# A change to a kernel

A Trainium2 kernel in Tile for eight cores. Each change is traced through the code before it is run; then its result is given, and at the end why.

## The inputs

From the reference program:

~~~python
D_MODEL = 1024
BATCH = 1
SEQ = 1024
DEPTH = 2
HEAD_DIM = 64
N_DIFF_HEADS = 6
DIFF_QK_DIM = HEAD_DIM // 2
N_GQA_HEADS = 6
N_GQA_KV_HEADS = 2
GQA_GROUP = N_GQA_HEADS // N_GQA_KV_HEADS
N_MEM_HEADS = 4
N_MEM = 256
GRID_W = 64
Q_BLOCK = 128
ROPE_THETA = 10000.0
NORM_EPS = 1e-6
DIFF_W = N_DIFF_HEADS * HEAD_DIM
GQA_W = N_GQA_HEADS * HEAD_DIM
GQA_KV_W = N_GQA_KV_HEADS * HEAD_DIM
MEM_W = N_MEM_HEADS * HEAD_DIM
D_MIX = DIFF_W + GQA_W + MEM_W
IN_SIZES = [DIFF_W, DIFF_W, DIFF_W, DIFF_W, GQA_W, GQA_KV_W, GQA_KV_W, GQA_W, MEM_W, MEM_W]
D_IN = sum(IN_SIZES)
IN_OFFSETS = [int(v) for v in np.cumsum(IN_SIZES)[:-1]]
kernel_name = "hybrid_diffattn_axialgqa_memxattn_encoder"
_drawn_inputs = setup_float32
def setup_float32(seed: int = 0) -> dict:
    key = jax.random.key(0)
    ks = jax.random.split(key, 14)
    f32 = jnp.float32
    n = jax.random.normal
    return {
        "x": n(ks[0], (BATCH, SEQ, D_MODEL), f32),
        "mem": n(ks[1], (BATCH, N_MEM, D_MODEL), f32),
        "pre_norm": 1.0 + 0.02 * n(ks[2], (DEPTH, D_MODEL), f32),
        "w_in": n(ks[3], (DEPTH, D_MODEL, D_IN), f32) * D_MODEL ** -0.5,
        "diff_lambda": 0.1 * n(ks[4], (DEPTH, 4, DIFF_QK_DIM), f32),
        "diff_subln": 1.0 + 0.02 * n(ks[5], (DEPTH, HEAD_DIM), f32),
        "gqa_q_norm": 1.0 + 0.02 * n(ks[6], (DEPTH, HEAD_DIM), f32),
        "gqa_k_norm": 1.0 + 0.02 * n(ks[7], (DEPTH, HEAD_DIM), f32),
        "mem_norm": 1.0 + 0.02 * n(ks[8], (DEPTH, D_MODEL), f32),
        "w_mem_kv": n(ks[9], (DEPTH, D_MODEL, 2 * MEM_W), f32) * D_MODEL ** -0.5,
        "w_out": n(ks[10], (DEPTH, D_MIX, D_MODEL), f32) * D_MIX ** -0.5,
        "post_norm": 1.0 + 0.02 * n(ks[11], (DEPTH, D_MODEL), f32),
    }
def setup_float32(seed=0):
    import zlib
    import numpy as np
    out = dict(_drawn_inputs(seed))
    spreads = {}
    factors = {'gqa_q_norm': 8.0,
     'gqa_k_norm': 8.0,
     'mem_norm': 8.0,
     'diff_lambda': 4.883,
     'diff_subln': 8.0}
    for name, (base, spread) in spreads.items():
        noise = np.random.default_rng([zlib.crc32(name.encode()), seed]).standard_normal(out[name].shape)
        drawn = base * np.exp(spread * noise) if base else spread * noise
        out[name] = __import__('jax').numpy.asarray(drawn.astype(out[name].dtype))
    for name, factor in factors.items():
        out[name] = (out[name] * factor).astype(out[name].dtype)
    return out
def setup_inputs():
    return {k: jnp.asarray(v).astype(jnp.bfloat16) for k, v in setup_float32(0).items()}
~~~

## The kernel

This version passes the check below.

~~~python
import math
from contextlib import ExitStack
import numpy as np
import concourse.bass as bass
from concourse import mybir
F32 = mybir.dt.float32
BF = mybir.dt.bfloat16
FP16 = mybir.dt.float16
AF = mybir.ActivationFunctionType
ALU = mybir.AluOpType
AX = mybir.AxisListType
GROUPS = [list(range(8))]
EPS = 1e-6
DW = 384 + 390
GW = 256 + 130
MW = 260
BIG, TINY = 1e30, 1e-20
def input_shard_spec():
    every = ("core_a", "core_b", "hbm")
    return {
        "x": (None, every, None),
        "mem_norm": ("core_a", None),
        "w_mem_kv": ("core_a", None, ("core_b", "hbm")),
    }
def _tables():
    t = np.arange(1024)
    inv = 10000.0 ** (-np.arange(0, 32, 2, dtype=np.float64) / 32)
    def cs(pos):
        a = pos[:, None] * inv[None, :]
        return np.cos(a), np.sin(a)
    lc, ls = cs(t)
    rc, rs = cs(t // 64)
    cc, s_c = cs(t % 64)
    iskey = ((t // 128) % 4 < 2).astype(np.float64)[:, None]
    out = np.concatenate([lc, lc, -ls, ls, rc, rc, cc, cc, -rs, rs, -s_c, s_c, iskey, 1.0 - iskey], axis=1)
    return np.ascontiguousarray(out.astype(np.float32))
def kernel(tc, ins, outs):
    nc = tc.nc
    out = outs[0]
    V, S, P, T = nc.vector, nc.scalar, nc.gpsimd, nc.tensor
    def bc(ap, axis, n):
        a = ap.unsqueeze(axis)
        shape = list(a.shape)
        shape[axis] = n
        return a.to_broadcast(shape)
    table = nc.inline_tensor(_tables(), name="rope_table")
    eyes = nc.inline_tensor(np.eye(128, dtype=np.float16), name="eye_table")
    with ExitStack() as es:
        cp = es.enter_context(tc.sbuf_pool(name="consts", bufs=1))
        wp = es.enter_context(tc.sbuf_pool(name="weights", bufs=1))
        sb = es.enter_context(tc.sbuf_pool(name="work", bufs=2))
        pp = es.enter_context(tc.psum_pool(name="psum", bufs=1))
        ET = mybir.EngineType
        es.enter_context(tc.manual_schedule(engines={ET.PE, ET.Activation, ET.DVE, ET.SP}))
        def ps_s(dt=F32):
            return pp.tile([128, 512 if dt == F32 else 1024], dt, tag="s", bufs=3, name="ps_s")
        def ps_st():
            return pp.tile([128, 2, 512], F32, tag="st", bufs=2, name="ps_st")
        def ps_pv():
            return pp.tile([128, 512], F32, tag="pv", bufs=1, name="ps_pv")
        x0 = cp.tile([128, 1024], BF, name="x0")
        nc.sync.dma_start(out=x0[:], in_=ins["x"][0, :, :])
        ident = cp.tile([128, 128], FP16, name="ident")
        nc.scalar.dma_start(out=ident[:], in_=eyes[:, :])
        gpre_r = cp.tile([16, 128], BF, name="gpre_r")
        nc.scalar.dma_start(out=gpre_r[:], in_=ins["pre_norm"][:, :].rearrange("l (k p) -> (l k) p", p=128))
        pid = nc.gpsimd.partition_id()
        rope = cp.tile([128, 194], F32, name="rope")
        P.dma_start(out=rope[:], in_=table[bass.ds(pid * 128, 128), :])
        srcs = [ins["w_in"][l, :, :].rearrange("(k p) c -> p k c", p=128) for l in range(2)]
        cols = {
            "dk": (384, 768),
            "dv": (768, 1152),
            "dq": (0, 384),
            "g": (1920, 2176),
            "gq": (1536, 1920),
            "m": (2560, 3072),
            "dg": (1152, 1536),
            "gg": (2176, 2560),
        }
        def load_w(l, nm):
            lo, hi = cols[nm]
            t = wp.tile([128, 8, hi - lo], BF, tag="w" + nm, name="w" + nm)
            nc.sync.dma_start(out=t[:], in_=srcs[l][:, :, lo:hi])
            ws[l][nm] = t
        def load_wout(l):
            t = wp.tile([128, 8, 1024], BF, tag="wout", name="wout")
            nc.sync.dma_start(out=t[:], in_=ins["w_out"][l, :, :].rearrange("(k p) c -> p k c", p=128))
            wout.append(t)
        ws = [{}, {}]
        wout = []
        for nm in ("dk", "dv", "dq"):
            load_w(0, nm)
        gmem_r = cp.tile([8, 128], BF, name="gmem_r")
        nc.scalar.dma_start(out=gmem_r[:], in_=ins["mem_norm"][0, :].rearrange("(k p) -> k p", p=128))
        gkn = cp.tile([128, 2, 64], BF, name="gkn")
        nc.scalar.dma_start(out=gkn[:], in_=ins["gqa_k_norm"][:, :].partition_broadcast(128))
        gqn = cp.tile([128, 2, 64], BF, name="gqn")
        nc.scalar.dma_start(out=gqn[:], in_=ins["gqa_q_norm"][:, :].partition_broadcast(128))
        sln = cp.tile([128, 2, 64], BF, name="sln")
        nc.scalar.dma_start(out=sln[:], in_=ins["diff_subln"][:, :].partition_broadcast(128))
        dlm = cp.tile([128, 2, 4, 32], BF, name="dlm")
        nc.scalar.dma_start(out=dlm[:], in_=ins["diff_lambda"][:, :, :].partition_broadcast(128))
        load_w(0, "g")
        memt = cp.tile([128, 2, 1024], BF, name="memt")
        nc.sync.dma_start(out=memt[:], in_=ins["mem"][0, :, :].rearrange("(t p) d -> p t d", p=128))
        wmem = cp.tile([128, 8, 128], BF, name="wmem")
        gpost = cp.tile([128, 2, 1024], BF, name="gpost")
        gate_scr = cp.tile([1, 4], FP16, name="gate_scr")
        def hold_loads(src):
            nc.sync.dma_start(out=gate_scr[0:1, 0:2], in_=src)
        mhalf = cp.tile([128, 8], F32, name="mhalf")
        P.memset(mhalf[:], -0.5)
        pd_ = cp.tile([128, DW], FP16, name="pd_")
        pg_ = cp.tile([128, GW], FP16, name="pg_")
        P.memset(pd_[:, 384:], 1.0)
        qbd = cp.tile([128, 3, 4, 128], FP16, name="qbd")
        V.memset(qbd[:], 0.0)
        identb = cp.tile([128, 128], BF, name="identb")
        V.tensor_copy(identb[:], ident[:])
        def rsqrt(ss, n, scale, tag):
            a = sb.tile([128, n], F32, tag=tag + "a", name=tag + "a")
            P.tensor_scalar(a[:], ss, scale, EPS, ALU.mult, ALU.add)
            r = sb.tile([128, n], F32, tag=tag + "r", name=tag + "r")
            P.tensor_tensor(r[:], a[:], mhalf[:, :n], ALU.pow)
            return r
        gT = cp.tile([128, 16], F32, name="gT")
        pt = ps_s(BF)
        T.transpose(pt[:, :16], gpre_r[:], identb[:16, :16])
        V.tensor_copy(gT[:], pt[:, :16])
        lcos = cp.tile([128, 32], FP16, name="lcos")
        lsin = cp.tile([128, 32], FP16, name="lsin")
        acos = rope[:, 64:128]
        asin = rope[:, 128:192]
        ident32 = cp.tile([128, 128], F32, name="ident32")
        ones16 = cp.tile([128, 128], FP16, name="ones16")
        ones32 = cp.tile([1, 128], F32, name="ones32")
        qg = cp.tile([128, 6, 128], FP16, name="qg")
        qm = cp.tile([128, 2, 2, 128], FP16, name="qm")
        pm = cp.tile([128, MW], FP16, name="pm")
        vm = cp.tile([128, MW], FP16, name="vm")
        subg = cp.tile([128, 2, 64], F32, name="subg")
        neglam = cp.tile([128, 2], F32, name="neglam")
        def axial_tables(g, l, scale, nm):
            c = cp.tile([128, 64], FP16, name=f"c_{nm}{l}")
            s = cp.tile([128, 64], FP16, name=f"s_{nm}{l}")
            gf = cp.tile([128, 64], F32, name=f"g_{nm}{l}")
            P.tensor_scalar(gf[:], g[:, l, :], scale, 0.0, ALU.mult, ALU.add)
            P.tensor_tensor(c[:], acos, gf[:], ALU.mult)
            s4 = s[:].rearrange("p (b t d) -> p b t d", b=2, t=2)
            a4 = asin.rearrange("p (b t d) -> p b t d", b=2, t=2)
            g4 = gf[:].rearrange("p (b t d) -> p b t d", b=2, t=2)
            P.tensor_tensor(s4[:, :, 0, :], a4[:, :, 0, :], g4[:, :, 1, :], ALU.mult)
            P.tensor_tensor(s4[:, :, 1, :], a4[:, :, 1, :], g4[:, :, 0, :], ALU.mult)
            return c, s
        big = cp.tile([128, 8 * (DW + GW)], FP16, name="big")
        dall = big[:, 0 : 8 * DW].rearrange("p (r f) -> p r f", r=8)
        gall = big[:, 8 * DW :].rearrange("p (r f) -> p r f", r=8)
        mall = cp.tile([128, 8, MW], FP16, name="mall")
        junk = cp.tile([128, 1024], FP16, name="junk")
        def gather(dst, src):
            with tc.collective(replica_groups=GROUPS, shared_outs=[dst], sems=1) as c:
                inc = c.remote_dma_broadcast_einops(dst, src, remote_sem=c.sems[0], repeat="R p f -> S p R f")
                c.wait_inc(c.sems[0], inc, acquire=[dst])
        def proj(hT, w):
            p = ps_s()
            n = w.shape[2]
            for k in range(8):
                T.matmul(p[:, 0:n], lhsT=hT[:, k, :], rhs=w[:, k, :], start=(k == 0), stop=(k == 7))
            return p
        def rope_lin(xs, nb, o):
            x4 = xs.rearrange("p (b t d) -> p b t d", b=nb, t=2)
            t1 = sb.tile([128, nb, 32], FP16, tag="r1", name="r1")
            t2 = sb.tile([128, nb, 2, 16], FP16, tag="r2", name="r2")
            V.tensor_tensor(t1[:], xs.rearrange("p (b d) -> p b d", b=nb), bc(lcos[:], 1, nb), ALU.mult)
            V.tensor_tensor(t2[:, :, 0, :], x4[:, :, 1, :], bc(lsin[:, 0:16], 1, nb), ALU.mult)
            V.tensor_tensor(t2[:, :, 1, :], x4[:, :, 0, :], bc(lsin[:, 16:32], 1, nb), ALU.mult)
            V.tensor_tensor(o, t1[:].rearrange("p b d -> p (b d)"), t2[:].rearrange("p b t d -> p (b t d)"), ALU.add)
        def rope_axial_a(xs, nh, tab, tag):
            c, s = tab
            sq = sb.tile([128, nh, 64], F32, tag="sq", name="sq")
            x3 = xs.rearrange("p (h d) -> p h d", h=nh)
            V.tensor_tensor(sq[:], x3, x3, ALU.mult)
            ss = sb.tile([128, nh], F32, tag="hss", name="hss")
            V.tensor_reduce(ss[:], sq[:], AX.X, ALU.add)
            r = rsqrt(ss[:], nh, 1.0 / 64, "h" + tag)
            t1 = sb.tile([128, nh, 64], FP16, tag="r1", name="r1")
            t2 = sb.tile([128, nh, 2, 2, 16], FP16, tag="r2", name="r2")
            x5 = xs.rearrange("p (h b t d) -> p h b t d", h=nh, b=2, t=2)
            s4 = s[:].rearrange("p (b t d) -> p b t d", b=2, t=2)
            V.tensor_tensor(t1[:], x3, bc(c[:], 1, nh), ALU.mult)
            for t in range(2):
                V.tensor_tensor(t2[:, :, :, t, :], x5[:, :, :, 1 - t, :], bc(s4[:, :, t, :], 1, nh), ALU.mult)
            t3 = sb.tile([128, nh, 64], FP16, tag="r3", name="r3")
            V.tensor_tensor(t3[:], t1[:], t2[:].rearrange("p h b t d -> p h (b t d)"), ALU.add)
            return t3, r
        def rope_axial_b(tr, o):
            V.tensor_tensor(o, tr[0][:], bc(tr[1][:], 2, 64), ALU.mult)
        def flip(src, cuts, dt=FP16):
            p = ps_s(dt)
            for i, (lo, hi) in enumerate(cuts):
                T.transpose(p[0 : hi - lo, i * 128 : (i + 1) * 128], src[:, lo:hi], ident[:])
            return p
        G128 = [(i * 128, (i + 1) * 128) for i in range(4)]
        G64 = [(i * 64, (i + 1) * 64) for i in range(6)]
        hm = cp.tile([128, 2, 8, 128], FP16, name="hm")
        gM = cp.tile([128, 8], F32, name="gM")
        mn = cp.tile([128, 2, 1024], FP16, name="mn")
        def mem_norms():
            ss = cp.tile([128, 2], F32, name="mss")
            for t in range(2):
                S.activation(junk[:], memt[:, t, :], AF.Square, accum_out=ss[:, t : t + 1])
            r = rsqrt(ss[:], 2, 1.0 / 1024, "mr")
            pt = ps_s(BF)
            T.transpose(pt[:, :8], gmem_r[:], identb[:8, :8])
            V.tensor_copy(gM[:], pt[:, :8])
            for t in range(2):
                V.tensor_scalar(mn[:, t, :], memt[:, t, :], r[:, t : t + 1], None, ALU.mult)
        def mem_flip(t, half):
            p = flip(mn[:, t, half * 512 : half * 512 + 512], G128)
            V.tensor_tensor(
                hm[:, t, half * 4 : half * 4 + 4, :],
                p[:, 0:512].rearrange("p (k t) -> p k t", k=4),
                bc(gM[:, 4 * half : 4 + 4 * half], 2, 128),
                ALU.mult,
            )
        def mem_proj():
            p = ps_s()
            for t in range(2):
                for k in range(8):
                    T.matmul(
                        p[:, t * 128 : (t + 1) * 128],
                        lhsT=hm[:, t, k, :],
                        rhs=wmem[:, k, :],
                        start=(k == 0),
                        stop=(k == 7),
                    )
            S.copy(
                vm[:].rearrange("p (g d) -> p g d", g=4)[:, :, 0:64],
                p[:, 0:256].rearrange("p (g d) -> p g d", g=4),
            )
            P.tensor_scalar(pm[:], vm[:], rope[:, 193:194], 0.0, ALU.mult, ALU.add)
            pk = ps_s()
            for k in range(8):
                T.matmul(pk[:, 0:256], lhsT=wmem[:, k, :], rhs=hm[:, :, k, :], start=(k == 0), stop=(k == 7))
            V.scalar_tensor_tensor(pm[:, 0:256], pk[:, 0:256], rope[:, 192:193], pm[:, 0:256], ALU.mult, ALU.add)
            gather(mall[:], pm[:])
        class Layer:
            pass
        def begin(L, l, xt, idt, dt):
            L.l, L.xt = l, xt
            L.w = ws[l]
            ss = sb.tile([128, 1], F32, tag="ss", name="ss")
            S.activation(junk[:], xt[:], AF.Square, accum_out=ss[:])
            L.hT = sb.tile([128, 8, 128], FP16, tag="hT", bufs=1, name="hT")
            for half in range(2):
                p = ps_s(dt)
                for j in range(4):
                    k = half * 4 + j
                    T.transpose(p[:, j * 128 : (j + 1) * 128], xt[:, k * 128 : (k + 1) * 128], idt[:])
                V.tensor_tensor(
                    L.hT[:, half * 4 : half * 4 + 4, :],
                    p[:, 0:512].rearrange("p (k t) -> p k t", k=4),
                    bc(gT[:, 8 * l + 4 * half : 8 * l + 4 * half + 4], 2, 128),
                    ALU.mult,
                )
            L.rstd = rsqrt(ss[:], 1, 1.0 / 1024, "rx")
            L.half_r = sb.tile([128, 1], F32, tag="half_r", name="half_r")
            P.tensor_scalar(L.half_r[:], L.rstd[:], 0.5, 0.0, ALU.mult, ALU.add)
            L.raw = sb.tile([128, 1024], FP16, tag="raw", bufs=1, name="raw")
            L.th = sb.tile([128, 1024], FP16, tag="th", bufs=1, name="th")
            L.gate = sb.tile([128, 1024], FP16, tag="gate", bufs=1, name="gate")
            L.mixed = sb.tile([128, 1024], FP16, tag="mixed", bufs=1, name="mixed")
            L.od = sb.tile([128, 12, 65], F32, tag="od", bufs=1, name="od")
        def diff_kv_1(L):
            p = proj(L.hT, L.w["dk"])
            xdk = sb.tile([128, 384], FP16, tag="xdk", name="xdk")
            S.activation(xdk[:], p[:, 0:384], AF.Copy, scale=L.rstd[:])
            L.kd = sb.tile([128, 384], FP16, tag="kd", name="kd")
            rope_lin(xdk[:], 12, L.kd[:])
        def diff_kv_2(L):
            p = proj(L.hT, L.w["dv"])
            S.activation(
                pd_[:, 384:].rearrange("p (h d) -> p h d", h=6)[:, :, 0:64],
                p[:, 0:384].rearrange("p (h d) -> p h d", h=6),
                AF.Copy,
                scale=L.rstd[:],
            )
        def diff_kv_3(L):
            p = flip(L.kd, G128[:3])
            V.tensor_copy(pd_[:, 0:384], p[:, 0:384])
            gather(dall, pd_[:])
        def diff_q_1(L):
            p = proj(L.hT, L.w["dq"])
            xdq = sb.tile([128, 384], FP16, tag="xdk", name="xdq")
            S.activation(xdq[:], p[:, 0:384], AF.Copy, scale=L.rstd[:])
            L.qd = sb.tile([128, 384], FP16, tag="kd", name="qd")
            rope_lin(xdq[:], 12, L.qd[:])
        def diff_q_2(L):
            p = flip(L.qd, G128[:3])
            for j in range(4):
                (V.tensor_copy if j % 2 else S.copy)(
                    qbd[32 * j : 32 * j + 32, :, j, :],
                    p[32 * j : 32 * j + 32, 0:384].rearrange("p (g q) -> p g q", g=3),
                )
        def gqa_kv_1(L):
            p = proj(L.hT, L.w["g"])
            xk = sb.tile([128, 128], FP16, tag="xk", name="xk")
            S.activation(xk[:], p[:, 0:128], AF.Copy, scale=L.rstd[:])
            S.activation(
                pg_[:, 256:].rearrange("p (h d) -> p h d", h=2)[:, :, 0:64],
                p[:, 128:256].rearrange("p (h d) -> p h d", h=2),
                AF.Copy,
                scale=L.rstd[:],
            )
            L.kg = sb.tile([128, 128], FP16, tag="kg", name="kg")
            L.kr = rope_axial_a(xk[:], 2, tabs[L.l][1], "k")
        def gqa_kv_2(L):
            rope_axial_b(L.kr, L.kg[:].rearrange("p (h d) -> p h d", h=2))
        def gqa_kv_3(L):
            p = flip(L.kg, G64[:2])
            V.tensor_copy(pg_[0:64, 0:256], p[0:64, 0:256])
            gather(gall, pg_[:])
        def gqa_q_1(L):
            p = proj(L.hT, L.w["gq"])
            xgq = sb.tile([128, 384], FP16, tag="xgq", name="xgq")
            S.activation(xgq[:], p[:, 0:384], AF.Copy, scale=L.rstd[:])
            L.gq = sb.tile([128, 384], FP16, tag="gq", name="gq")
            L.qr = rope_axial_a(xgq[:], 6, tabs[L.l][0], "q")
        def gqa_q_2(L):
            rope_axial_b(L.qr, L.gq[:].rearrange("p (h d) -> p h d", h=6))
        def gqa_q_3(L):
            p = flip(L.gq, G64)
            V.tensor_copy(qg[0:64, :, :], p[0:64, 0:768].rearrange("p (h q) -> p h q", h=6))
        def gating(L, p, lo, hi):
            S.activation(L.th[:, lo:hi], p, AF.Tanh, scale=L.half_r[:])
            V.tensor_scalar(L.raw[:, lo:hi], p, L.half_r[:], None, ALU.mult)
            V.scalar_tensor_tensor(L.gate[:, lo:hi], L.th[:, lo:hi], 1.0, L.raw[:, lo:hi], ALU.add, ALU.mult)
        def mem_q_1(L):
            p = proj(L.hT, L.w["m"])
            L.xmq = sb.tile([128, 256], FP16, tag="xmq", name="xmq")
            S.activation(L.xmq[:], p[:, 0:256], AF.Copy, scale=L.rstd[:])
            gating(L, p[:, 256:512], 768, 1024)
        def mem_q_2(L):
            p = flip(L.xmq, G128[:2])
            for j in range(2):
                V.tensor_copy(
                    qm[64 * j : 64 * j + 64, :, j, :],
                    p[64 * j : 64 * j + 64, 0:256].rearrange("p (h q) -> p h q", h=2),
                )
        def diff_gate(L):
            p = proj(L.hT, L.w["dg"])
            gating(L, p[:, 0:384], 0, 384)
            g6 = L.gate[:, 0:384].rearrange("p (h d) -> p h d", h=6)
            P.tensor_tensor(g6, g6, bc(subg[:, L.l, :], 1, 6), ALU.mult)
        def gqa_gate(L):
            p = proj(L.hT, L.w["gg"])
            gating(L, p[:, 0:384], 384, 768)
        def values(po, pe, kt2, n, v):
            for u in range(2):
                kt = 2 * kt2 + u
                for j in range(n):
                    T.matmul(
                        po[:, j * 65 : (j + 1) * 65],
                        lhsT=pe[:, u, j * 128 : (j + 1) * 128],
                        rhs=v(kt, j),
                        start=(kt == 0 and j == 0),
                        stop=(kt == 7 and j == n - 1),
                        skip_group_check=True,
                    )
        def diff_values(g):
            return lambda kt, j: dall[:, kt, 384 + (2 * g + j // 2) * 65 : 384 + (2 * g + j // 2) * 65 + 65]
        def diff_attention(L, groups, filler):
            steps = [(g, kt2) for g in groups for kt2 in range(4)]
            pes, pos = {}, {}
            def scores(g, kt2):
                st = ps_st()
                for u in range(2):
                    T.matmul(
                        st[:, u, :],
                        lhsT=dall[:, 2 * kt2 + u, g * 128 : (g + 1) * 128],
                        rhs=qbd[:, g, :, :],
                        start=True,
                        stop=True,
                    )
                pe = sb.tile([128, 2, 512], BF, tag="pe", bufs=4, name="pe")
                S.activation(pe[:], st[:], AF.Exp, scale=32.0**-0.5)
                pes[g, kt2] = pe
            scores(*steps[0])
            for i, (g, kt2) in enumerate(steps):
                if i + 1 < len(steps):
                    scores(*steps[i + 1])
                if filler:
                    filler.pop(0)()
                if kt2 == 0:
                    pos[g] = ps_pv()
                values(pos[g], pes[g, kt2], kt2, 4, diff_values(g))
                if kt2 == 3:
                    V.tensor_copy(
                        L.od[:, 4 * g : 4 * g + 4, :], pos[g][:, 0:260].rearrange("p (j d) -> p j d", j=4)
                    )
        def diff_finish(L):
            rd = sb.tile([128, 12], F32, tag="rd", bufs=1, name="rd")
            V.reciprocal(rd[:], L.od[:, :, 64])
            L.rd = rd
            rl = sb.tile([128, 6], F32, tag="rl", bufs=1, name="rl")
            r2 = rd[:].rearrange("p (h t) -> p h t", t=2)
            V.tensor_scalar(rl[:], r2[:, :, 1], neglam[:, L.l : L.l + 1], None, ALU.mult)
            o5 = L.od[:].rearrange("p (h t) d -> p h t d", t=2)
            d1 = sb.tile([128, 6, 64], F32, tag="d1", bufs=1, name="d1")
            d2 = sb.tile([128, 6, 64], F32, tag="d2", bufs=1, name="d2")
            V.tensor_tensor(d1[:], o5[:, :, 0, 0:64], bc(r2[:, :, 0], 2, 64), ALU.mult)
            P.tensor_tensor(d2[:], o5[:, :, 1, 0:64], bc(rl[:], 2, 64), ALU.mult)
            V.tensor_tensor(d1[:], d1[:], d2[:], ALU.add)
            V.tensor_tensor(d2[:], d1[:], d1[:], ALU.mult)
            ssd = sb.tile([128, 6], F32, tag="ssd", bufs=1, name="ssd")
            V.tensor_reduce(ssd[:], d2[:], AX.X, ALU.add)
            rr = rsqrt(ssd[:], 6, 1.0 / 64, "d")
            g6 = L.gate[:, 0:384].rearrange("p (h d) -> p h d", h=6)
            V.tensor_tensor(d1[:], d1[:], g6, ALU.mult)
            V.tensor_tensor(
                L.mixed[:, 0:384].rearrange("p (h d) -> p h d", h=6), d1[:], bc(rr[:], 2, 64), ALU.mult
            )
        def diff_check(L):
            ext = sb.tile([128, 2], F32, tag="ext", name="ext")
            V.tensor_reduce(ext[:, 0:1], L.od[:, :, 64], AX.X, ALU.max)
            V.tensor_reduce(ext[:, 1:2], L.rd[:], AX.X, ALU.max)
            bad16 = sb.tile([128, 2], FP16, tag="bad16", name="bad16")
            V.tensor_scalar(bad16[:, 0:1], ext[:, 0:1], BIG, None, ALU.is_gt)
            V.tensor_scalar(bad16[:, 1:2], ext[:, 1:2], 1.0 / TINY, None, ALU.is_gt)
            p = ps_s()
            T.matmul(p[0:1, 0:2], lhsT=ones16[:, 0:1], rhs=bad16[:], start=True, stop=True)
            badf = sb.tile([1, 1], F32, tag="badf", name="badf")
            V.tensor_reduce(badf[:], p[0:1, 0:2], AX.X, ALU.add)
            L.badi = sb.tile([1, 1], mybir.dt.int32, tag="badi", name="badi")
            V.tensor_copy(L.badi[:], badf[:])
        def diff_exact(L):
            for g in range(3):
                mx = sb.tile([128, 4, 2], F32, tag="mxf", bufs=1, name="mxf")
                for j in range(4):
                    for hf in range(2):
                        p = ps_s()
                        T.matmul(
                            p[:],
                            lhsT=qbd[:, g, j, :],
                            rhs=dall[:, 4 * hf : 4 * hf + 4, g * 128 : (g + 1) * 128],
                            start=True,
                            stop=True,
                        )
                        V.tensor_reduce(mx[:, j, hf : hf + 1], p[:], AX.X, ALU.max)
                nmf = sb.tile([128, 4], F32, tag="nmf", bufs=1, name="nmf")
                V.tensor_reduce(nmf[:], mx[:], AX.X, ALU.max, negate=True)
                p = ps_s()
                for j in range(4):
                    T.matmul(
                        p[0:1, j * 128 : (j + 1) * 128], lhsT=nmf[:, j : j + 1], rhs=ident32[:], start=True, stop=True
                    )
                nrf = sb.tile([1, 512], F32, tag="nrf", bufs=1, name="nrf")
                S.copy(nrf[:], p[0:1, :])
                po = ps_pv()
                for kt2 in range(4):
                    st = ps_st()
                    for u in range(2):
                        T.matmul(
                            st[:, u, :], lhsT=ones32[:], rhs=nrf[:], start=True, stop=False, skip_group_check=True
                        )
                        T.matmul(
                            st[:, u, :],
                            lhsT=dall[:, 2 * kt2 + u, g * 128 : (g + 1) * 128],
                            rhs=qbd[:, g, :, :],
                            start=False,
                            stop=True,
                            skip_group_check=True,
                        )
                    pe = sb.tile([128, 2, 512], BF, tag="pe", bufs=4, name="pe")
                    S.activation(pe[:], st[:], AF.Exp, scale=32.0**-0.5)
                    values(po, pe, kt2, 4, diff_values(g))
                V.tensor_copy(L.od[:, 4 * g : 4 * g + 4, :], po[:, 0:260].rearrange("p (j d) -> p j d", j=4))
            diff_finish(L)
        def mem_max(L):
            L.nmm = sb.tile([128, 4], FP16, tag="nmm", name="nmm")
            for hp in range(2):
                p = ps_s()
                for j in range(2):
                    T.matmul(
                        p[:, j * 256 : (j + 1) * 256],
                        lhsT=qm[:, hp, j, :],
                        rhs=mall[:, 4 * L.l + hp, 0:256],
                        start=True,
                        stop=True,
                    )
                V.tensor_reduce(
                    L.nmm[:, 2 * hp : 2 * hp + 2], p[:].rearrange("p (h m) -> p h m", h=2), AX.X, ALU.max, negate=True
                )
        def mem_row(L):
            p = ps_s()
            for h in range(4):
                T.matmul(
                    p[0:1, h * 128 : (h + 1) * 128], lhsT=L.nmm[:, h : h + 1], rhs=ident[:], start=True, stop=True
                )
            L.nrow = sb.tile([1, 512], FP16, tag="nrow", name="nrow")
            S.copy(L.nrow[:], p[0:1, :])
        def mem_scores(L):
            st = ps_st()
            for t in range(2):
                T.matmul(st[:, t, :], lhsT=ones16[0:1, :], rhs=L.nrow[:], start=True, stop=False, skip_group_check=True)
                for hp in range(2):
                    T.matmul(
                        st[:, t, hp * 256 : (hp + 1) * 256],
                        lhsT=mall[:, 4 * L.l + hp, t * 128 : (t + 1) * 128],
                        rhs=qm[:, hp, :, :],
                        start=False,
                        stop=True,
                        skip_group_check=True,
                    )
            L.pem = sb.tile([128, 2, 512], FP16, tag="pem", bufs=1, name="pem")
            S.activation(L.pem[:], st[:], AF.Exp, scale=0.125)
        def mem_values(L):
            po = ps_pv()
            for h in range(4):
                for t in range(2):
                    c0 = t * 130 + (h % 2) * 65
                    T.matmul(
                        po[:, h * 65 : (h + 1) * 65],
                        lhsT=L.pem[:, t, h * 128 : (h + 1) * 128],
                        rhs=mall[:, 4 * L.l + 2 + h // 2, c0 : c0 + 65],
                        start=(t == 0),
                        stop=(t == 1),
                    )
            o4 = po[:, 0:260].rearrange("p (h d) -> p h d", h=4)
            rc = sb.tile([128, 4], F32, tag="rc", name="rc")
            V.reciprocal(rc[:], o4[:, :, 64])
            on = sb.tile([128, 4, 64], FP16, tag="on", name="on")
            V.tensor_tensor(on[:], o4[:, :, 0:64], bc(rc[:], 2, 64), ALU.mult)
            P.tensor_tensor(
                L.mixed[:, 768:1024], on[:].rearrange("p h d -> p (h d)"), L.gate[:, 768:1024], ALU.mult
            )
        def gqa_max_steps(L):
            L.mx = [sb.tile([128, 3, 2], F32, tag=f"mx{kv}", name=f"mx{kv}") for kv in range(2)]
            L.nm = [sb.tile([128, 3], FP16, tag=f"nm{kv}", name=f"nm{kv}") for kv in range(2)]
            def step(kv, j, hf):
                def f():
                    p = ps_s()
                    T.matmul(
                        p[:],
                        lhsT=qg[0:64, 3 * kv + j, :],
                        rhs=gall[0:64, 4 * hf : 4 * hf + 4, kv * 128 : (kv + 1) * 128],
                        start=True,
                        stop=True,
                    )
                    V.tensor_reduce(L.mx[kv][:, j, hf : hf + 1], p[:], AX.X, ALU.max)
                    if j == 2 and hf == 1:
                        V.tensor_reduce(L.nm[kv][:], L.mx[kv][:], AX.X, ALU.max, negate=True)
                return f
            return [step(kv, j, hf) for kv in range(2) for j in range(3) for hf in range(2)]
        def gqa_row(L, kv):
            p = ps_s()
            for j in range(3):
                T.matmul(
                    p[64:65, j * 128 : (j + 1) * 128], lhsT=L.nm[kv][:, j : j + 1], rhs=ident[:], start=True, stop=True
                )
            S.copy(qg[64:65, 3 * kv : 3 * kv + 3, :], p[64:65, 0:384].rearrange("p (n q) -> p n q", n=3))
        def gqa_attention(L, filler):
            steps = [(kv, kt2) for kv in range(2) for kt2 in range(4)]
            pes, pos = {}, {}
            def scores(kv, kt2):
                st = ps_st()
                for u in range(2):
                    T.matmul(
                        st[:, u, 0:384],
                        lhsT=gall[:, 2 * kt2 + u, kv * 128 : (kv + 1) * 128],
                        rhs=qg[:, 3 * kv : 3 * kv + 3, :],
                        start=True,
                        stop=True,
                    )
                pe = sb.tile([128, 2, 384], FP16, tag="pe", bufs=4, name="pe")
                S.activation(pe[:], st[:, :, 0:384], AF.Exp)
                pes[kv, kt2] = pe
            scores(*steps[0])
            for i, (kv, kt2) in enumerate(steps):
                if i + 1 < len(steps):
                    scores(*steps[i + 1])
                if filler:
                    filler.pop(0)()
                if kt2 == 0:
                    pos[kv] = ps_pv()
                values(
                    pos[kv], pes[kv, kt2], kt2, 3, lambda kt, j: gall[:, kt, 256 + kv * 65 : 256 + kv * 65 + 65]
                )
                if kt2 == 3:
                    o3 = pos[kv][:, 0:195].rearrange("p (h d) -> p h d", h=3)
                    rg = sb.tile([128, 3], F32, tag="rg", name="rg")
                    V.reciprocal(rg[:], o3[:, :, 64])
                    for j in range(3):
                        c0 = 384 + (3 * kv + j) * 64
                        V.scalar_tensor_tensor(
                            L.mixed[:, c0 : c0 + 64],
                            o3[:, j, 0:64],
                            rg[:, j : j + 1],
                            L.gate[:, c0 : c0 + 64],
                            ALU.mult,
                            ALU.mult,
                        )
        def fallback(L):
            _, (bad,) = nc.values_load_multi_w_load_instructions(
                L.badi[0:1, 0:1], engines=[ET.PE, ET.Activation, ET.DVE, ET.Pool, ET.SP], min_val=0, max_val=256
            )
            with tc.If(bad > 0, preferred_fallthrough_block=False):
                diff_exact(L)
        def out_proj(L):
            l = L.l
            mT = sb.tile([128, 8, 128], FP16, tag="mT", bufs=1, name="mT")
            order = [6, 7, 0, 1, 2, 3, 4, 5]
            def turn(q):
                p = flip(L.mixed, [(k * 128, (k + 1) * 128) for k in order[4 * q : 4 * q + 4]])
                for i, eng in ((0, S.copy), (1, V.tensor_copy)):
                    eng(
                        mT[:, 4 * q + 2 * i : 4 * q + 2 * i + 2, :],
                        p[:, 256 * i : 256 * i + 256].rearrange("p (k t) -> p k t", k=2),
                    )
            yps = ps_st()
            def mm(hf, lo, hi):
                for i in range(lo, hi):
                    T.matmul(
                        yps[:, hf, :],
                        lhsT=mT[:, i, :],
                        rhs=wout[l][:, order[i], hf * 512 : (hf + 1) * 512],
                        start=(i == 0),
                        stop=(i == 7),
                        skip_group_check=True,
                    )
            turn(0)
            turn(1)
            sy = sb.tile([128, 2], F32, tag="sy", name="sy")
            yg = sb.tile([128, 1024], F32, tag="yg", bufs=1, name="yg")
            def half(hf):
                cs = slice(hf * 512, (hf + 1) * 512)
                S.activation(junk[:, 0:512], yps[:, hf, :], AF.Square, accum_out=sy[:, hf : hf + 1])
                V.tensor_tensor(yg[:, cs], yps[:, hf, :], gpost[:, l, cs], ALU.mult)
            mm(0, 0, 8)
            half(0)
            mm(1, 0, 8)
            half(1)
            sy1 = sb.tile([128, 1], F32, tag="sy1", name="sy1")
            P.tensor_tensor(sy1[:], sy[:, 0:1], sy[:, 1:2], ALU.add)
            ry = rsqrt(sy1[:], 1, 1.0 / 1024, "ry")
            xn = sb.tile([128, 1024], FP16 if l == 0 else BF, tag=f"xn{l}", bufs=1, name=f"xn{l}")
            npc = 2 if l == 0 else 4
            wd = 1024 // npc
            for q in range(npc):
                cs = slice(q * wd, (q + 1) * wd)
                V.scalar_tensor_tensor(xn[:, cs], yg[:, cs], ry[:], L.xt[:, cs], ALU.mult, ALU.add)
            L.xn = xn
        A = Layer()
        begin(A, 0, x0, identb, BF)
        V.tensor_copy(lcos[:], rope[:, 0:32])
        V.tensor_copy(lsin[:], rope[:, 32:64])
        P.memset(pg_[:], 1.0)
        P.memset(vm[:], 1.0)
        tabs = [[None, axial_tables(gkn, 0, 1.0, "k")], [None, None]]
        diff_kv_1(A)
        diff_kv_2(A)
        diff_kv_3(A)
        hold_loads(pd_[0:1, 0:2])
        nc.sync.dma_start(out=wmem[:], in_=ins["w_mem_kv"][0, :, :].rearrange("(k p) c -> p k c", p=128))
        for nm in ("gq", "m", "dg", "gg"):
            load_w(0, nm)
        load_wout(0)
        nc.sync.dma_start(out=gpost[:], in_=ins["post_norm"][:, :].partition_broadcast(128))
        diff_q_1(A)
        gqa_kv_1(A)
        diff_q_2(A)
        gqa_kv_2(A)
        gqa_kv_3(A)
        V.memset(ones16[:], 1.0)
        V.memset(qg[:], 0.0)
        V.memset(qm[:], 0.0)
        mem_norms()
        for t in range(2):
            for half in range(2):
                mem_flip(t, half)
        tabs[0][0] = axial_tables(gqn, 0, 0.125, "q")
        P.memset(ones32[:], 1.0)
        P.tensor_copy(ident32[:], ident[:])
        lprod = cp.tile([128, 2, 2, 32], F32, name="lprod")
        P.tensor_tensor(lprod[:], dlm[:, :, 0::2, :], dlm[:, :, 1::2, :], ALU.mult)
        lsum = cp.tile([128, 4], F32, name="lsum")
        V.tensor_reduce(lsum[:], lprod[:].rearrange("p a b c -> p (a b) c"), AX.X, ALU.add)
        lexp = cp.tile([128, 4], F32, name="lexp")
        S.activation(lexp[:], lsum[:], AF.Exp)
        for l in range(2):
            li = 0.8 - 0.6 * math.exp(-0.3 * l)
            P.tensor_scalar(subg[:, l, :], sln[:, l, :], 1.0 - li, 0.0, ALU.mult, ALU.add)
            P.tensor_tensor(
                neglam[:, l : l + 1], lexp[:, 2 * l + 1 : 2 * l + 2], lexp[:, 2 * l : 2 * l + 1], ALU.subtract
            )
            P.tensor_scalar(neglam[:, l : l + 1], neglam[:, l : l + 1], -li, 0.0, ALU.add, ALU.add)
        mem_proj()
        diff_attention(A, [0], [])
        gqa_q_1(A)
        mem_q_1(A)
        gqa_q_2(A)
        diff_attention(A, [1], [])
        gqa_q_3(A)
        mem_q_2(A)
        steps = gqa_max_steps(A)
        diff_gate(A)
        gqa_gate(A)
        diff_attention(A, [2], steps)
        while steps:
            steps.pop(0)()
        tabs[1] = [axial_tables(gqn, 1, 0.125, "q"), axial_tables(gkn, 1, 1.0, "k")]
        gqa_row(A, 0)
        diff_finish(A)
        gqa_row(A, 1)
        fill = [
            lambda: diff_check(A),
            lambda: mem_max(A),
            lambda: mem_row(A),
        ]
        for nm in ("dk", "dv", "dq", "g", "gq", "m", "dg", "gg"):
            load_w(1, nm)
        gqa_attention(A, fill)
        mem_scores(A)
        mem_values(A)
        fallback(A)
        out_proj(A)
        load_wout(1)
        B = Layer()
        begin(B, 1, A.xn, ident, FP16)
        diff_kv_1(B)
        diff_kv_2(B)
        diff_kv_3(B)
        diff_q_1(B)
        gqa_kv_1(B)
        diff_q_2(B)
        mem_q_1(B)
        gqa_kv_2(B)
        gqa_kv_3(B)
        gqa_q_1(B)
        mem_q_2(B)
        mem_max(B)
        diff_gate(B)
        gqa_q_2(B)
        mem_row(B)
        gqa_gate(B)
        gqa_q_3(B)
        mem_scores(B)
        mem_values(B)
        steps = gqa_max_steps(B)
        diff_attention(B, [0, 1, 2], steps)
        while steps:
            steps.pop(0)()
        gqa_row(B, 0)
        gqa_row(B, 1)
        diff_finish(B)
        gqa_attention(B, [lambda: diff_check(B)])
        fallback(B)
        out_proj(B)
        xt = B.xn
        pieces = [big[:, q * 2048 : (q + 1) * 2048].bitcast(BF).rearrange("p (r f) -> p r f", r=8) for q in range(4)]
        ov = out[0, :, :].rearrange("(r p) d -> p r d", p=128)
        with tc.collective(replica_groups=GROUPS, shared_outs=pieces, sems=4) as c:
            incs = [
                c.remote_dma_broadcast_einops(
                    pieces[q], xt[:, q * 256 : (q + 1) * 256], remote_sem=c.sems[q], repeat="R p f -> S p R f"
                )
                for q in range(4)
            ]
            for q in range(4):
                c.wait_inc(c.sems[q], incs[q], acquire=[pieces[q]])
        for q in range(4):
            nc.sync.dma_start(out=ov[:, :, q * 256 : (q + 1) * 256], in_=pieces[q])
~~~

## The check

Each version is built for the chip and then run in the instruction-level simulator with its race detector on. The run must end, and the outputs must be finite and agree with the reference within bounds. A version can fail by a data race, a semaphore race, a deadlock, NaN or inf, wrong values, a read of memory that it has not written, or a refusal by the build. The simulator fills memory that was never written with NaN and refuses most reads of bytes that still belong to an earlier tile. Tile gives a tile its slot at its first write; tiles of one tag take their slots in the order in which the code first writes them, while other ready work may be reordered; a deadlock over slots is found when the kernel is built.

## Change 1, to the kernel above

~~~diff
--- before.py
+++ after.py
@@ -106,9 +106,13 @@
         nc.sync.dma_start(out=memt[:], in_=ins["mem"][0, :, :].rearrange("(t p) d -> p t d", p=128))
         wmem = cp.tile([128, 8, 128], BF, name="wmem")
         gpost = cp.tile([128, 2, 1024], BF, name="gpost")
-        gate_scr = cp.tile([1, 4], FP16, name="gate_scr")
+        holds = []
+        gate_scr = cp.tile([1, 64], FP16, name="gate_scr")
         def hold_loads(src):
-            nc.sync.dma_start(out=gate_scr[0:1, 0:2], in_=src)
+            i = 2 * len(holds)
+            if src.dtype != FP16:
+                src = src.bitcast(FP16)
+            holds.append(nc.sync.dma_start(out=gate_scr[0:1, i : i + 2], in_=src))
         mhalf = cp.tile([128, 8], F32, name="mhalf")
         P.memset(mhalf[:], -0.5)
         pd_ = cp.tile([128, DW], FP16, name="pd_")
@@ -158,10 +162,23 @@
         gall = big[:, 8 * DW :].rearrange("p (r f) -> p r f", r=8)
         mall = cp.tile([128, 8, MW], FP16, name="mall")
         junk = cp.tile([128, 1024], FP16, name="junk")
-        def gather(dst, src):
-            with tc.collective(replica_groups=GROUPS, shared_outs=[dst], sems=1) as c:
-                inc = c.remote_dma_broadcast_einops(dst, src, remote_sem=c.sems[0], repeat="R p f -> S p R f")
-                c.wait_inc(c.sems[0], inc, acquire=[dst])
+        fin = cp.tile([128, 4, 8, 256], BF, name="fin")
+        class Exchange:
+            def __init__(self, dsts):
+                self.stack = ExitStack()
+                self.dsts = dsts
+                self.c = self.stack.enter_context(
+                    tc.collective(replica_groups=GROUPS, shared_outs=dsts, sems=len(dsts))
+                )
+                self.incs = [None] * len(dsts)
+            def send(self, i, src):
+                self.incs[i] = self.c.remote_dma_broadcast_einops(
+                    self.dsts[i], src, remote_sem=self.c.sems[i], repeat="R p f -> S p R f"
+                )
+            def wait(self, i):
+                self.c.wait_inc(self.c.sems[i], self.incs[i], acquire=[self.dsts[i]])
+            def close(self):
+                self.stack.close()
         def proj(hT, w):
             p = ps_s()
             n = w.shape[2]
@@ -244,7 +261,7 @@
             for k in range(8):
                 T.matmul(pk[:, 0:256], lhsT=wmem[:, k, :], rhs=hm[:, :, k, :], start=(k == 0), stop=(k == 7))
             V.scalar_tensor_tensor(pm[:, 0:256], pk[:, 0:256], rope[:, 192:193], pm[:, 0:256], ALU.mult, ALU.add)
-            gather(mall[:], pm[:])
+            A.x.send(2, pm[:])
         class Layer:
             pass
         def begin(L, l, xt, idt, dt):
@@ -289,7 +306,7 @@
         def diff_kv_3(L):
             p = flip(L.kd, G128[:3])
             V.tensor_copy(pd_[:, 0:384], p[:, 0:384])
-            gather(dall, pd_[:])
+            L.x.send(0, pd_[:])
         def diff_q_1(L):
             p = proj(L.hT, L.w["dq"])
             xdq = sb.tile([128, 384], FP16, tag="xdk", name="xdq")
@@ -320,7 +337,7 @@
         def gqa_kv_3(L):
             p = flip(L.kg, G64[:2])
             V.tensor_copy(pg_[0:64, 0:256], p[0:64, 0:256])
-            gather(gall, pg_[:])
+            L.x.send(1, pg_[:])
         def gqa_q_1(L):
             p = proj(L.hT, L.w["gq"])
             xgq = sb.tile([128, 384], FP16, tag="xgq", name="xgq")
@@ -618,11 +635,11 @@
                         mT[:, 4 * q + 2 * i : 4 * q + 2 * i + 2, :],
                         p[:, 256 * i : 256 * i + 256].rearrange("p (k t) -> p k t", k=2),
                     )
-            yps = ps_st()
+            yps = [ps_s(), ps_s()]
             def mm(hf, lo, hi):
                 for i in range(lo, hi):
                     T.matmul(
-                        yps[:, hf, :],
+                        yps[hf][:],
                         lhsT=mT[:, i, :],
                         rhs=wout[l][:, order[i], hf * 512 : (hf + 1) * 512],
                         start=(i == 0),
@@ -635,8 +652,8 @@
             yg = sb.tile([128, 1024], F32, tag="yg", bufs=1, name="yg")
             def half(hf):
                 cs = slice(hf * 512, (hf + 1) * 512)
-                S.activation(junk[:, 0:512], yps[:, hf, :], AF.Square, accum_out=sy[:, hf : hf + 1])
-                V.tensor_tensor(yg[:, cs], yps[:, hf, :], gpost[:, l, cs], ALU.mult)
+                S.activation(junk[:, 0:512], yps[hf][:], AF.Square, accum_out=sy[:, hf : hf + 1])
+                V.tensor_tensor(yg[:, cs], yps[hf][:], gpost[:, l, cs], ALU.mult)
             mm(0, 0, 8)
             half(0)
             mm(1, 0, 8)
@@ -652,6 +669,7 @@
                 V.scalar_tensor_tensor(xn[:, cs], yg[:, cs], ry[:], L.xt[:, cs], ALU.mult, ALU.add)
             L.xn = xn
         A = Layer()
+        A.x = Exchange([dall, gall, mall[:]])
         begin(A, 0, x0, identb, BF)
         V.tensor_copy(lcos[:], rope[:, 0:32])
         V.tensor_copy(lsin[:], rope[:, 32:64])
@@ -663,70 +681,95 @@
         diff_kv_3(A)
         hold_loads(pd_[0:1, 0:2])
         nc.sync.dma_start(out=wmem[:], in_=ins["w_mem_kv"][0, :, :].rearrange("(k p) c -> p k c", p=128))
-        for nm in ("gq", "m", "dg", "gg"):
-            load_w(0, nm)
-        load_wout(0)
-        nc.sync.dma_start(out=gpost[:], in_=ins["post_norm"][:, :].partition_broadcast(128))
         diff_q_1(A)
         gqa_kv_1(A)
         diff_q_2(A)
         gqa_kv_2(A)
         gqa_kv_3(A)
+        hold_loads(pg_[0:1, 0:2])
+        load_w(0, "gq")
+        load_w(0, "m")
+        hold_loads(ws[0]["gq"][0:1, 0, 0:2])
+        load_w(0, "dg")
+        hold_loads(ws[0]["m"][0:1, 0, 0:2])
+        load_w(0, "gg")
+        hold_loads(ws[0]["dg"][0:1, 0, 0:2])
+        load_wout(0)
+        hold_loads(ws[0]["gg"][0:1, 0, 0:2])
+        nc.sync.dma_start(out=gpost[:], in_=ins["post_norm"][:, :].partition_broadcast(128))
         V.memset(ones16[:], 1.0)
+        mem_norms()
         V.memset(qg[:], 0.0)
         V.memset(qm[:], 0.0)
-        mem_norms()
-        for t in range(2):
-            for half in range(2):
-                mem_flip(t, half)
         tabs[0][0] = axial_tables(gqn, 0, 0.125, "q")
         P.memset(ones32[:], 1.0)
         P.tensor_copy(ident32[:], ident[:])
         lprod = cp.tile([128, 2, 2, 32], F32, name="lprod")
         P.tensor_tensor(lprod[:], dlm[:, :, 0::2, :], dlm[:, :, 1::2, :], ALU.mult)
         lsum = cp.tile([128, 4], F32, name="lsum")
-        V.tensor_reduce(lsum[:], lprod[:].rearrange("p a b c -> p (a b) c"), AX.X, ALU.add)
         lexp = cp.tile([128, 4], F32, name="lexp")
-        S.activation(lexp[:], lsum[:], AF.Exp)
-        for l in range(2):
-            li = 0.8 - 0.6 * math.exp(-0.3 * l)
-            P.tensor_scalar(subg[:, l, :], sln[:, l, :], 1.0 - li, 0.0, ALU.mult, ALU.add)
-            P.tensor_tensor(
-                neglam[:, l : l + 1], lexp[:, 2 * l + 1 : 2 * l + 2], lexp[:, 2 * l : 2 * l + 1], ALU.subtract
-            )
-            P.tensor_scalar(neglam[:, l : l + 1], neglam[:, l : l + 1], -li, 0.0, ALU.add, ALU.add)
-        mem_proj()
-        diff_attention(A, [0], [])
-        gqa_q_1(A)
-        mem_q_1(A)
-        gqa_q_2(A)
-        diff_attention(A, [1], [])
-        gqa_q_3(A)
-        mem_q_2(A)
+        def lambdas():
+            V.tensor_reduce(lsum[:], lprod[:].rearrange("p a b c -> p (a b) c"), AX.X, ALU.add)
+            S.activation(lexp[:], lsum[:], AF.Exp)
+            for l in range(2):
+                li = 0.8 - 0.6 * math.exp(-0.3 * l)
+                P.tensor_scalar(subg[:, l, :], sln[:, l, :], 1.0 - li, 0.0, ALU.mult, ALU.add)
+                P.tensor_tensor(
+                    neglam[:, l : l + 1], lexp[:, 2 * l + 1 : 2 * l + 2], lexp[:, 2 * l : 2 * l + 1], ALU.subtract
+                )
+                P.tensor_scalar(neglam[:, l : l + 1], neglam[:, l : l + 1], -li, 0.0, ALU.add, ALU.add)
+        mem_flip(0, 0)
+        mem_flip(0, 1)
+        A.x.wait(0)
         steps = gqa_max_steps(A)
-        diff_gate(A)
-        gqa_gate(A)
-        diff_attention(A, [2], steps)
-        while steps:
-            steps.pop(0)()
+        diff_attention(
+            A,
+            [0, 1, 2],
+            [
+                lambda: mem_flip(1, 0),
+                lambda: mem_flip(1, 1),
+                lambda: mem_proj(),
+                lambda: lambdas(),
+                lambda: gqa_q_1(A),
+                lambda: mem_q_1(A),
+                lambda: gqa_q_2(A),
+                lambda: (gqa_q_3(A), A.x.wait(1)),
+                lambda: (mem_q_2(A), steps.pop(0)()),
+                lambda: (steps.pop(0)(), steps.pop(0)()),
+                lambda: (diff_gate(A), steps.pop(0)()),
+                lambda: (gqa_gate(A), steps.pop(0)(), steps.pop(0)()),
+            ],
+        )
+        gqa_row(A, 0)
         tabs[1] = [axial_tables(gqn, 1, 0.125, "q"), axial_tables(gkn, 1, 1.0, "k")]
-        gqa_row(A, 0)
-        diff_finish(A)
-        gqa_row(A, 1)
-        fill = [
-            lambda: diff_check(A),
-            lambda: mem_max(A),
-            lambda: mem_row(A),
-        ]
         for nm in ("dk", "dv", "dq", "g", "gq", "m", "dg", "gg"):
             load_w(1, nm)
-        gqa_attention(A, fill)
-        mem_scores(A)
-        mem_values(A)
+        A.x.wait(2)
+        def gqa_fill(L):
+            return [
+                lambda: (steps.pop(0)(), steps.pop(0)()),
+                lambda: (steps.pop(0)(), steps.pop(0)()),
+                lambda: (steps.pop(0)(), steps.pop(0)()),
+                lambda: gqa_row(L, 1),
+            ]
+        gqa_attention(
+            A,
+            gqa_fill(A)[:3]
+            + [
+                lambda: mem_max(A),
+                lambda: (gqa_row(A, 1), mem_row(A)),
+                lambda: mem_scores(A),
+                lambda: diff_finish(A),
+                lambda: mem_values(A),
+            ],
+        )
+        diff_check(A)
+        A.x.close()
         fallback(A)
         out_proj(A)
         load_wout(1)
         B = Layer()
+        B.x = Exchange([dall, gall] + [fin[:, q, :, :] for q in range(4)])
         begin(B, 1, A.xn, ident, FP16)
         diff_kv_1(B)
         diff_kv_2(B)
@@ -748,9 +791,9 @@
         mem_scores(B)
         mem_values(B)
         steps = gqa_max_steps(B)
-        diff_attention(B, [0, 1, 2], steps)
-        while steps:
-            steps.pop(0)()
+        B.x.wait(0)
+        B.x.wait(1)
+        diff_attention(B, [0, 1, 2], [steps.pop(0) for _ in range(12)])
         gqa_row(B, 0)
         gqa_row(B, 1)
         diff_finish(B)
@@ -758,16 +801,11 @@
         fallback(B)
         out_proj(B)
         xt = B.xn
-        pieces = [big[:, q * 2048 : (q + 1) * 2048].bitcast(BF).rearrange("p (r f) -> p r f", r=8) for q in range(4)]
         ov = out[0, :, :].rearrange("(r p) d -> p r d", p=128)
-        with tc.collective(replica_groups=GROUPS, shared_outs=pieces, sems=4) as c:
-            incs = [
-                c.remote_dma_broadcast_einops(
-                    pieces[q], xt[:, q * 256 : (q + 1) * 256], remote_sem=c.sems[q], repeat="R p f -> S p R f"
-                )
-                for q in range(4)
-            ]
-            for q in range(4):
-                c.wait_inc(c.sems[q], incs[q], acquire=[pieces[q]])
         for q in range(4):
-            nc.sync.dma_start(out=ov[:, :, q * 256 : (q + 1) * 256], in_=pieces[q])
+            B.x.send(2 + q, xt[:, q * 256 : (q + 1) * 256])
+        for q in range(4):
+            B.x.wait(2 + q)
+        B.x.close()
+        for q in range(4):
+            nc.sync.dma_start(out=ov[:, :, q * 256 : (q + 1) * 256], in_=fin[:, q, :, :])
~~~

### Trace

1. The hunks in order.
 - `hold_loads`: `gate_scr` grows from 4 to 64 FP16; each call writes its own pair, with a bitcast for BF sources.
 - `gather` becomes `Exchange`, with one semaphore per destination and separate `send`, `wait` and `close`; new `fin`, [128,4,8,256] BF.
 - `mem_proj`, `diff_kv_3` and `gqa_kv_3` now only send (indices 2, 0, 1).
 - `out_proj`: `yps` moves from one `st` tile to two `s` tiles.
 - Layer A: `A.x` is opened before `begin`; loads are held one after another; `mem_flip`, `lambdas`, `gqa_q_*`, gates and max steps become fillers of one three-group `diff_attention`; `gqa_row(A, 1)`, `mem_scores`, `diff_finish` and `mem_values` become fillers of `gqa_attention`.
 - Layer B: `B.x` covers `dall`, `gall` and four slices of `fin`; waits 0 and 1 come before `diff_attention`; the output goes through `fin`.

2. Space. `fin` takes 4*8*256*2 = 16384 bytes per partition. The const pool comes to about 78.5 KB (`big` 18560, `fin` 16384, `mall` 4160, `hm`, `mn`, `memt` and `gpost` 4096 each, and the rest), weights 49152 + 16384 = 65536, and work about 59 KB. About 203 KB against about 208 KiB leaves roughly 10 KB. It fits.

3. Holds. There are six calls: `pd_`, `pg_`, `gq`, `m`, `dg`, `gg`. The last has i = 10 and writes 10:12 of 64. `ws[0]["gq"][0:1, 0, 0:2]` is two BF elements, so the bitcast gives two FP16 elements; source and destination match and no cast arises. Could SP stall for ever on `pg_`? `gqa_kv_3` needs `wg`, queued earlier by `load_w(0, "g")`, and its other inputs are earlier too. No cycle there.

4. Waits removed with `gather`. In layer A, `dall` is first read in `scores(*steps[0])`, after `A.x.wait(0)`. `gall` is first read in a max step; filler 7 is `(gqa_q_3(A), A.x.wait(1))` and the first pop is in filler 8. `mall` is first read in `mem_max`, after `A.x.wait(2)`; its send is in `mem_proj`, filler 2, so `incs[2]` is set. In B both waits come before `diff_attention`; the max steps run there as fillers, and `mem_max(B)` reads the old `mall`. Each destination has its own semaphore. How `tc.collective` orders its entry is not printed; the order of uses shown does not conflict with it.

5. Count of max steps. `gqa_max_steps` gives 12, six per kv. Fillers 8 to 11 pop 1 + 2 + 1 + 2 = 6, which completes `nm[0]`; `gqa_row(A, 0)` then reads it. The first three gqa fillers pop 2 + 2 + 2 = 6 and complete `nm[1]`. The counts close.

6. `out_proj` on tag `s` (3 slots). The first writes run: flip of `turn(0)`, flip of `turn(1)`, `yps[0]`, `yps[1]`. The fourth takes the slot freed once the first flip's two copies are done, and those are issued before it. The early `ps_s()` calls do not matter, since a slot is given at the first write. PSUM still totals 3 + 2*2 + 1 = 8 banks.

7. Tag `st` (2 slots) in `gqa_attention`. At i=5, `scores(1,2)` takes a slot, then filler 5 runs `mem_scores`, which takes another. Each earlier `st` is released by an Exp already issued ahead on ACT. No circular wait arises on this tag.

8. Order of `gqa_row(A, 1)`. The list is: 0–2 pops, 3 `mem_max`, 4 `(gqa_row(A, 1), mem_row(A))`, 5 `mem_scores`, 6 `diff_finish`, 7 `mem_values`. In the loop `scores(*steps[i + 1])` comes before `filler.pop(0)()`. At i=3 `scores(1,0)` is issued; at i=4 `scores(1,1)` is issued, and only then filler 4. Both read `qg[:, 3:6, :]`, whose row 64 is still 0 from `V.memset(qg[:], 0.0)`. Those four key tiles get exp without the max subtracted, while kt2 = 2 and 3 get it subtracted. With gains of 8 on q and k, the scores can pass the FP16 range of `pe`. A fault in values, or inf, exists here if the kernel runs.

9. Tag `pv`, declared `tag="pv", bufs=1`. Which tiles are alive at i=7? At i=0 `pos[0] = ps_pv()`; at i=3 `values` finishes it and the DVE lines read it, so it is released. At i=4 `pos[1] = ps_pv()` and `values(..., kt2=0)` writes it, taking the only slot. At i=5 and 6 more matmuls accumulate into it. At i=7 (kv=1, kt2=3) no further scores are issued; the filler `lambda: mem_values(A)` runs first, and its `po = ps_pv()` is written by
 `T.matmul(po[:, h * 65 : (h + 1) * 65], ...)`.
 That write needs the `pv` slot.

10. Can `pos[1]` be released before it? Its last accesses are `values(pos[1], pes[1, 3], 3, ...)` and then `V.reciprocal(rg[:], o3[:, :, 64])` and the three `scalar_tensor_tensor` lines, all under `if kt2 == 3` and all after the filler. PE is in `manual_schedule(engines={ET.PE, ET.Activation, ET.DVE, ET.SP})`, so `mem_values`' matmul stands ahead of `values(..., 3)` on PE. It waits for the slot; the slot waits for DVE reads; those reads wait for matmuls behind it on PE. DVE is held in order as well: `mem_values` puts its `V.reciprocal(rc[:], ...)` before the reads of `pos[1]`. The cycle is closed, and order of first writes on the tag gives no way round it.

11. Do other fillers touch `pv`? In `diff_attention` the fillers use `ps_s` only (`mem_flip`, `mem_proj`, `proj`, flips, max steps). In B, `mem_values(B)` comes before `diff_attention`, and `gqa_attention(B, ...)` holds only `diff_check`, which uses `ps_s`. The fault is confined to layer A.

12. Weighing. Step 10 is certain on every schedule and concerns slots, so it should be found while the kernel is built. The late `gqa_row(A, 1)` of step 8 would spoil values only in a run, which is not reached. The forecast is a deadlock over the single `pv` slot.

Verdict before the run: it deadlocks (chance of passing: 2 in 100).

### Result

The version deadlocked.

~~~text
concourse.bass_interp.DeadlockException: Deadlock detected!
Tile ps_pv_873 (needed by I-874, InstMatmult from kernel.py::540) is waiting for a slot of tag 'pv' of pool 'psum' (bufs=1); all of that tag's slots are held by ps_pv_817.
If the tiles on a line above must be live at the same time, raise bufs= for their tag or give some of them another tag.
Core 0, ins I-875, InstMatmult from kernel.py::540 deadlocked waiting for instruction I-874, InstMatmult from kernel.py::540 to start in instruction I-875
Core 0, ins I-876, InstMatmult from kernel.py::540 deadlocked waiting for instruction I-875, InstMatmult from kernel.py::540 to start in instruction I-876
Core 0, ins I-880, InstMatmult from kernel.py::540 deadlocked waiting for instruction I-875, InstMatmult from kernels/tile_own_1
~~~

## Trying a fix

Steps 9 and 10 found it: ps_pv_873 is `po` of `mem_values(A)`, needed by I-874, and ps_pv_817 is `pos[1]`, whose last matmuls follow on PE. The fix moves `mem_values` behind `gqa_attention`. Step 8's slip is mended too: `gqa_row(A, 1)` moves ahead of `scores(1, 0)`.

~~~diff
--- before.py
+++ after.py
@@ -750,6 +750,5 @@
                 lambda: (steps.pop(0)(), steps.pop(0)()),
                 lambda: (steps.pop(0)(), steps.pop(0)()),
-                lambda: (steps.pop(0)(), steps.pop(0)()),
-                lambda: gqa_row(L, 1),
+                lambda: (steps.pop(0)(), steps.pop(0)(), gqa_row(L, 1)),
             ]
         gqa_attention(
@@ -758,10 +757,10 @@
             + [
                 lambda: mem_max(A),
-                lambda: (gqa_row(A, 1), mem_row(A)),
+                lambda: mem_row(A),
                 lambda: mem_scores(A),
                 lambda: diff_finish(A),
-                lambda: mem_values(A),
             ],
         )
+        mem_values(A)
         diff_check(A)
         A.x.close()
~~~

`po` is now first written after every use of `pos[1]` is issued, so `pv` can pass on. The sixth pop in filler 2 completes `nm[1]`, `gqa_row` follows it, and `scores(1, 0)` comes at i=3. Seven fillers fit eight steps, and no buffer grows. What remains open is what the deadlock may have hidden: `B.x` stays open across the `tc.If` of `fallback(B)`, and the space total is only approximate. Chance of passing: 74 in 100.

The patched version passed the check.

The run confirms that the build gets past `pv` and the check is met; the patched version was not run on a chip. The patch cures the fault. It gives up `mem_values(A)` as a filler, so those matmuls now follow the attention; putting its `po` on tag `s` is another possible mend. The move of `gqa_row` was not tested alone, so the run does not prove the need for it.

## Why change 1 failed

The deciding rule is that with `bufs=1` a second tile of the tag waits for the slot until the first is released. The message gives the slot count and the wait; that PE and DVE keep the code's order comes from `manual_schedule`. Before the change, `mem_values(A)` was called after `gqa_attention(A, fill)` had returned, when the reads of `pos[1]` were already issued.

On a chip. The build stops while the instructions are being ordered, so no program exists and nothing reaches a chip.

The trace in hindsight. Step 10 decided it, resting on step 9's walk to i=7. The space sum of step 2 and the holds of step 3 fit the patched version, which keeps those lines and passed. The late `gqa_row(A, 1)` of step 8 was never run, since the build stopped first. In the patched version it is issued in filler 2, after the sixth max step and before `scores(1,0)` at i=3.

To carry over. When a whole stage is moved into the filler list of a loop, check for each tag on which the stage writes a new tile whether all of the tag's slots are still held at that trip by tiles whose last uses stand, in an engine order that is kept, behind the stage's first write of that tile or behind work that waits for it.
